# A change to a kernel

A Trainium2 kernel in Tile for eight cores. Each change is traced through the code before it is run; then its result is given, and at the end why.

## The inputs

From the reference program:

~~~python
D_MODEL = 1024
BATCH = 1
SEQ = 256
DEPTH = 2
N_META = 16
HG_HEADS = 8
HG_DK = 128
HG_DV = D_MODEL // HG_HEADS
HG_DIM_K = HG_HEADS * HG_DK
HG_DIM_V = HG_HEADS * HG_DV
CHUNK = 16
PAD_FRONT = (-N_META) % CHUNK
CONV_DIM = D_MODEL
CONV_WIDTH = 31
D_FF = 2816
N_EXPERTS = 8
TOP_K = 2
D_FF_EXPERT = 3584
N_DENSE = (DEPTH + 1) // 2
N_MOE = DEPTH // 2
DN_ALPHA = (2 * DEPTH) ** 0.25
DN_BETA = (8 * DEPTH) ** -0.25
LN_EPS = 1e-5
RMS_EPS = 1e-6
OFF_Q = 0
OFF_F = OFF_Q + HG_DIM_K
OFF_I = OFF_F + HG_DIM_K
OFF_OG = OFF_I + HG_DIM_V
OFF_CV = OFF_OG + HG_DIM_V
OFF_CG = OFF_CV + CONV_DIM
OFF_GA = OFF_CG + CONV_DIM
OFF_GB = OFF_GA + D_MODEL
IN_COLS = OFF_GB + D_MODEL
kernel_name = "hgrn2_conformer_gated_moe_deepnorm"
~~~

## The kernel

This version passes the check below. Parts that the changes do not touch are left out, as marked.

~~~python
from concourse import mybir
import concourse.bass as bass
import numpy as np
import ml_dtypes
BF = mybir.dt.bfloat16
F32 = mybir.dt.float32
F16 = mybir.dt.float16
I32 = mybir.dt.int32
ALU = mybir.AluOpType
AF = mybir.ActivationFunctionType
AX = mybir.AxisListType
G8 = [list(range(8))]
T = 272
TP = 288
ALPHA = 4.0 ** 0.25
LN_EPS = 1e-5
RMS_EPS = 1e-6
def input_shard_spec():
    A = ("core_a", "core_b", "hbm")
    return {
        "lower_bounds": (None, A),
        "hg_norm_g": (None, A),
# ... lines 23 to 36 left out
def _consts(nc):
# ... lines 38 to 45 left out
    mm = np.tile(m, (4, 1, 1))
# ... lines 47 to 62 left out
    iota = np.tile(np.arange(512, dtype=np.float16)[None], (128, 1))
    ci = nc.inline_tensor(iota, name="ciota")
    return cb, pack.shape[1], ci
def kernel(tc, ins, outs):
    nc = tc.nc
    out = outs[0]
    PE, V, S, P, SY = nc.tensor, nc.vector, nc.scalar, nc.gpsimd, nc.sync
# ... lines 70 to 72 left out
    def dep(ins_from, ins_to):
        tc.add_manual_dep(ins_from.ins, ins_to.ins.name, mybir.DependencyInfo(mybir.DependencyClass.Sync, mybir.DependencyReason.DATA), reason="pace")
    def bcast(outs_ins):
        with tc.collective(replica_groups=G8, shared_outs=[o for o, _, _, _ in outs_ins], sems=len(outs_ins)) as cc:
            for i, (o, x, kind, pat) in enumerate(outs_ins):
                cc.remote_dma_broadcast_einops(o, x, remote_sem=cc.sems[i], **{kind: pat})
            for i, (o, x, kind, pat) in enumerate(outs_ins):
                cc.wait_inc(cc.sems[i], 16, acquire=[o])
    OFF_A, OFF_B, OFF_C = 0, 39936, 39936 + 22528
    EXP = 22528
    W_TOTAL = OFF_C + 3 * EXP
    wpool_cm = tc.sbuf_pool(name="wp", bufs=1)
    wp = wpool_cm.__enter__()
    cp_cm = tc.sbuf_pool(name="cp", bufs=1)
    cp = cp_cm.__enter__()
    def wt(name, shape, off):
        return wp.tile(shape, BF, name=name, offset=off)
# ... lines 90 to 98 left out
    MOE = {}
    def moe_tiles():
        offs = {
            0: (OFF_C, OFF_C + 7168, OFF_C + 14336),
            1: (OFF_C + EXP, OFF_C + EXP + 7168, OFF_C + EXP + 14336),
            2: (OFF_C + 2 * EXP, OFF_C + 2 * EXP + 7168, OFF_C + 2 * EXP + 14336),
            3: (OFF_A, OFF_A + 7168, OFF_A + 14336),
            4: (OFF_A + 22528, OFF_A + 22528 + 7168, OFF_B),
        }
        offs[5] = (OFF_B + 8192, OFF_B + 15360, offs[0][2])
        offs[6] = (offs[0][0], offs[0][1], offs[1][2])
        offs[7] = (offs[1][0], offs[1][1], offs[2][2])
        return offs
    moffs = moe_tiles()
    def load_win(l, g):
        return SY.dma_start(
            out=win[l][g][:],
            in_=ins["w_in"][l].rearrange("(k p) (g c) -> p k g c", p=128, g=8)[:, :, g, bass.ds(pid_sp * 128, 128)],
        )
    def load_sq(l, w, name):
        return SY.dma_start(out=w[l][:], in_=ins[name][l].rearrange("(k p) c -> p k c", p=128))
    lay_cm = tc.sbuf_pool(name="lay", bufs=1)
    sb = lay_cm.__enter__()
    pp_cm = tc.psum_pool(name="pp", bufs=1)
    pp = pp_cm.__enter__()
    def bank(tag, bufs, dt=F32):
        return pp.tile([128, 512] if dt == F32 else [128, 1024], dt, name=tag, tag=tag, bufs=bufs)
    def pj(dt=F32):
        return bank("pj", 3, dt)
    def ps(dt=F32):
        return bank("ms", 2, dt)
    xt = [wt(f"xt{i}", [128, 1024], OFF_C + 2 * EXP + 2048 * i) for i in range(3)]
    cbt = cp.tile([128, ncb], BF, name="cbt")
    o = 0
    def take(n):
        nonlocal o
        r = (o, o + n)
        o += n
        return r
    r_id, r_one, r_o128, r_tri, r_hi, r_lo, r_mask, r_blk, r_oc = [take(n) for n in (128, 128, 128, 128, 128, 128, 480, 4, 4)]
    ident = cbt[:, r_id[0]:r_id[1]]
    ones = cbt[:, r_one[0]:r_one[1]]
    o128 = cbt[:, r_o128[0]:r_o128[1]]
    triu = cbt[:, r_tri[0]:r_tri[1]]
    ahi = cbt[:, r_hi[0]:r_hi[1]]
# ... lines 144 to 146 left out
    onescol = cbt[:, r_oc[0]:r_oc[1]]
    SY.dma_start(out=xt[1][:], in_=ins["x"][0, 0:128, :])
    S.dma_start(out=xt[2][:], in_=ins["x"][0, 128:256, :])
    SY.dma_start(out=xt[0][0:16, :], in_=ins["meta_tokens"][:, :])
    S.dma_start(out=cbt[:], in_=cb[:, :])
    vec = cp.tile([128, 128], BF, name="vec")
    lvec = cp.tile([128, 128], BF, name="lvec")
    V.memset(vec[:], 0.0)
    V.memset(lvec[:], 0.0)
    r = 0
    for nm, n in (("ln_in_g", 8), ("ln_in_b", 8), ("ln1_g", 16), ("ln1_b", 16), ("ln2_g", 16), ("ln2_b", 16)):
        src = ins[nm][:].rearrange("(k p) -> k p", p=128) if n == 8 else ins[nm][:, :].rearrange("l (k p) -> (l k) p", p=128)
        S.dma_start(out=lvec[r:r + n, :], in_=src)
        r += n
    for nm, r0, n in (("lower_bounds", 0, 2), ("hg_norm_g", 2, 2), ("conv_b", 66, 2), ("conv_ln_g", 68, 2), ("conv_ln_b", 70, 2)):
        S.dma_start(out=vec[r0:r0 + n, :], in_=ins[nm][:, :])
    S.dma_start(out=vec[4:66, :], in_=ins["conv_w"][:, :, :].rearrange("l w c -> (l w) c"))
    for g in (1, 0, 5, 4, 2, 3, 6, 7):
        load_win(0, g)
    iota = cp.tile([128, 512], F16, name="iota")
    wr = cp.tile([128, 8, 8], BF, name="wr")
    lng = cp.tile([128, 2, 128], BF, name="lng")
    gob = cp.tile([2, 2, 128], BF, name="gob")
    mhalf = cp.tile([128, 4], F32, name="mhalf")
    V.memset(mhalf[:], -0.5)
    hT = sb.tile([128, 8, TP], BF, name="hT")
    P.memset(hT[:], 0.0)
    Yb = [sb.tile([128, 2, TP], BF, name=f"Y{i}") for i in range(9)]
    F0 = sb.tile([128, TP], F32, name="F0")
    P.memset(Yb[0][:], 0.0)
    P.memset(F0[:], 1.0)
    vt = sb.tile([128, 3, 128], BF, name="vt")
    P.memset(vt[:], 0.0)
    att8 = sb.tile([128, 256], BF, name="att8")
    att00 = sb.tile([128, 32], BF, name="att00")
    att56 = sb.tile([128, 2, 128], BF, name="att56")
# ... lines 183 to 185 left out
    ub = sb.tile([128, 302], BF, name="ub")
    P.memset(ub[:], 0.0)
    x1p = sb.tile([128, TP], BF, name="x1p")
    P.memset(x1p[:], 0.0)
    yp = sb.tile([128, TP], BF, name="yp")
    P.memset(yp[:], 0.0)
    VT = cp.tile([128, 72], F32, name="VT")
    LT = cp.tile([128, 80], F32, name="LT")
    p1 = ps(BF)
    PE.transpose(p1[:, 0:128], lvec[:], ident)
    V.tensor_copy(LT[:], p1[:, 0:80])
    p2 = ps(BF)
    PE.transpose(p2[:, 0:128], vec[:], ident)
    V.tensor_copy(VT[:], p2[:, 0:72])
    lbt = cp.tile([128, 8], F32, name="lbt")
    V.memset(lbt[:, 0:1], 0.0)
    V.tensor_tensor(lbt[:, 2:3], VT[:, 1:2], VT[:, 0:1], ALU.subtract)
    S.activation(lbt[:, 3:4], lbt[:, 2:3], AF.Tanh, scale=0.5)
    V.tensor_scalar(lbt[:, 1:2], lbt[:, 3:4], 0.5, 0.5, ALU.mult, ALU.add)
    lbA = cp.tile([128, 2], F32, name="lbA")
    lbB = cp.tile([128, 2], F32, name="lbB")
    lbC = cp.tile([128, 2], F32, name="lbC")
    V.tensor_scalar(lbA[:], lbt[:, 0:2], 0.5, -0.5, ALU.mult, ALU.add)
    V.tensor_scalar(lbB[:], lbt[:, 0:2], -0.5, 0.5, ALU.mult, ALU.add)
    V.tensor_scalar(lbC[:], lbt[:, 0:2], 0.5, 0.5, ALU.mult, ALU.add)
    for i, (n, c0) in enumerate(((16, 15), (128, 31), (128, 159))):
        st = sb.tile([128, 2, 6], F32, name=f"bst{i}")
        V.bn_stats(st[0:n, 0, :], xt[i][0:n, 0:512])
        V.bn_stats(st[0:n, 1, :], xt[i][0:n, 512:1024])
        mv = sb.tile([128, 4], F32, name=f"mv{i}")
        V.bn_aggr(mv[0:n, 0:2], st[0:n, :, :].rearrange("p a b -> p (a b)"))
        V.tensor_scalar(mv[0:n, 2:3], mv[0:n, 1:2], LN_EPS, None, ALU.add)
        P.tensor_tensor(mv[0:n, 3:4], mv[0:n, 2:3], mhalf[0:n, 0:1], ALU.pow)
        xn = sb.tile([128, 1024], BF, name=f"xn{i}", tag="ev", bufs=3)
        V.tensor_scalar(xn[0:n, :], xt[i][0:n, :], mv[0:n, 0:1], mv[0:n, 3:4], ALU.subtract, ALU.mult)
        pt = pj(BF)
        for k in range(8):
            PE.transpose(pt[:, k * 128:k * 128 + n], xn[0:n, k * 128:(k + 1) * 128], ident[0:n, 0:n])
        for k in range(8):
            if k % 2:
                S.activation(hT[:, k, c0:c0 + n], pt[:, k * 128:k * 128 + n], AF.Identity, scale=LT[:, k:k + 1], bias=LT[:, 8 + k:9 + k])
            else:
                V.tensor_scalar(hT[:, k, c0:c0 + n], pt[:, k * 128:k * 128 + n], LT[:, k:k + 1], LT[:, 8 + k:9 + k], ALU.mult, ALU.add)
    gbx = []
    for j, (gc, bc) in enumerate(((16, 32), (48, 64))):
        t = cp.tile([128, 8, 2], BF, name=f"gbx{j}")
# ... lines 232 to 234 left out
    gown = cp.tile([128, 4], F32, name="gown")
    V.tensor_copy(gown[:, 0:1], LT[:, 16:24][:, bass.ds(pid_v, 1)])
    V.tensor_copy(gown[:, 1:2], LT[:, 48:56][:, bass.ds(pid_v, 1)])
    V.tensor_scalar(gown[:, 2:4], gown[:, 0:2], 0.5, None, ALU.mult)
    diag = [None, None]
    def build_diag(l):
        d = sb.tile([128, 31, 128], BF, name=f"diag{l}", tag="diag")
        for j in range(31):
            P.tensor_scalar(d[:, j, :], ident, VT[:, 4 + 31 * l + j:5 + 31 * l + j], 0.5, ALU.mult, ALU.mult)
        diag[l] = d
    build_diag(0)
    BLK = ((0, 128), (32, 160), (160, 288))
    CB = ((0, 32), (32, 160), (160, 288))
    def tokstats(x288, name):
        sq = sb.tile([128, TP], BF, name=f"sq{name}", tag="sq", bufs=2)
        S.activation(sq[:], x288, AF.Square)
        p = ps()
        for b, (a, z) in enumerate(BLK):
            PE.matmul(p[:, b:b + 1], x288[:, a:z], onescol[:, 1:2], start=True, stop=True)
        for b, (a, z) in enumerate(BLK):
            PE.matmul(p[:, 3 + b:4 + b], sq[:, a:z], onescol[:, 1:2], start=True, stop=True)
        st = sb.tile([128, 6], F32, name=f"st{name}", tag="st", bufs=2)
        V.tensor_copy(st[:], p[:, 0:6])
        return st
    def coef(sg, name):
        s = sb.tile([128, 6], F32, name=f"s{name}", tag="cfs", bufs=2)
        V.tensor_reduce(s[:], sg[:].rearrange("p r f -> p f r"), AX.X, ALU.add)
        nmu = sb.tile([128, 3], F32, name=f"nmu{name}", tag="cfm", bufs=2)
        V.tensor_scalar(nmu[:], s[:, 0:3], -1.0, None, ALU.mult)
        v = sb.tile([128, 3], F32, name=f"v{name}", tag="cfv", bufs=2)
        V.tensor_tensor(v[:], nmu[:], s[:, 0:3], ALU.mult)
        V.tensor_tensor(v[:], v[:], s[:, 3:6], ALU.add)
        V.tensor_scalar(v[:], v[:], 0.0, LN_EPS, ALU.max, ALU.add)
        rstd = sb.tile([128, 3], F32, name=f"rstd{name}", tag="cfr", bufs=2)
        P.tensor_tensor(rstd[:], v[:], mhalf[:, 0:3], ALU.pow)
        return nmu, v, rstd
    def diagmm(p, col, name):
        dg = sb.tile([128, TP], BF, name=f"dg{name}", tag="dg", bufs=2)
        for b, (a, z) in enumerate(CB):
            V.tensor_scalar(dg[:, a:z], ident[:, 0:z - a], col[:, b:b + 1], None, ALU.mult)
            PE.matmul(p[:, a:z], ones, dg[:, a:z], start=True, stop=True)
    def ln_aux(sg, name):
        nmu, v, rstd = coef(sg, name)
        pR = ps()
        diagmm(pR, rstd, name)
        ms = sb.tile([128, 3, 2], BF, name=f"ms{name}", tag="cfms", bufs=2)
        V.tensor_copy(ms[:, :, 0], nmu[:])
        V.tensor_tensor(ms[:, :, 1], v[:], rstd[:], ALU.mult)
        pM = ps()
        for b, (a, z) in enumerate(CB):
            PE.matmul(pM[0:2, a:z], ms[:, b, :], ident[:, 0:z - a], start=True, stop=True)
        rs = sb.tile([128, TP], F32, name=f"rs{name}", tag="rs")
        V.tensor_copy(rs[:], pR[:, 0:TP])
        rows = sb.tile([2, TP], BF, name=f"rows{name}", tag="rows")
        S.activation(rows[:], pM[0:2, 0:TP], AF.Copy)
        return rs, rows, rstd
    def rank_rows(parts, gb, dst):
        for w, c, n in parts:
            p = ps()
            for k in range(8):
                PE.matmul(p[0:2, 0:n], gb[:, k, :], w[:, k, 0:n], start=(k == 0), stop=(k == 7))
            S.activation(dst[0:2, c:c + n], p[0:2, 0:n], AF.Copy)
    def own_res(src, lnx, j, name, want):
        p = ps()
        rs, rows, _ = lnx
        PE.matmul(p[:, 0:T], gob[0:2, j, :], rows[0:2, 15:15 + T], start=True, stop=True)
        t = sb.tile([128, T], F32, name=f"own{name}", tag="own")
        V.tensor_tensor(t[:], src, p[:, 0:T], ALU.add)
        V.tensor_tensor(t[:], t[:], rs[:, 15:15 + T], ALU.mult)
        return t
    def layer_mix(l, aux, emit):
        def main(g, stop):
            p = pj()
            for k in range(8):
                PE.matmul(p[:, 0:T], win[l][g][:, k, :], hT[:, k, 15:15 + T], start=(k == 0), stop=(stop and k == 7))
            return p
        lnx = None
        plain = aux is None
        def rank(p, g):
            if not plain:
                PE.matmul(p[:, 0:T], rk1[0:2, g * 128:g * 128 + 128], lnx[1][0:2, 15:15 + T], start=False, stop=True)
        def zev(p, nm):
            if plain:
                return p[:, 0:T]
            z = sb.tile([128, T], BF, name=f"z{nm}{l}", tag="z", bufs=3)
            V.tensor_tensor(z[:], p[:, 0:T], lnx[0][:, 15:15 + T], ALU.mult)
            return z[:]
# ... lines 322 to 329 left out
        th = sb.tile([128, T], F32, name=f"th{l}", tag="th")
# ... lines 331 to 334 left out
        tg = sb.tile([128, T], BF, name=f"tg{l}", tag="tg")
# ... lines 336 to 339 left out
        hres = sb.tile([128, T], F32, name=f"hres{l}", tag="hres")
        hown = sb.tile([128, T], BF, name=f"hown{l}", tag="hown")
# ... lines 342 to 344 left out
        pc = ps()
        def conv(a, z):
            for j in range(a, z):
                PE.matmul(pc[:, 0:T], diag[l][:, j, :], ub[:, j:j + T], start=(j == 0), stop=(j == 30))
        ad = bank("ad", 1)
        tots = [F0]
        for lv in range(5):
            B = 1 << lv
# ... lines 353 to 355 left out
            tt = sb.tile([128, n // 2], F32, name=f"tot{l}_{lv}", tag=f"tot{lv}")
# ... lines 357 to 364 left out
        def level(lv):
            Y = Yb[lv]
            for j in range(9):
                if j == 0:
                    d = ad[0:32, 320 + 32 * lv:352 + 32 * lv]
                else:
                    a, jj = (j - 1) // 4, (j - 1) % 4
                    d = ad[32 * jj:32 * jj + 32, lv * 64 + a * 32:lv * 64 + a * 32 + 32]
                PE.matmul(d, Y[:, 1, 32 * j:32 * j + 32], Y[:, 0, 32 * j:32 * j + 32], start=True, stop=True)
        conv(0, 12)
        level(0)
        conv(12, 18)
        level(1)
        conv(18, 24)
        level(2)
        conv(24, 31)
        level(3)
        S.activation(yp[:, 15:15 + T], pc[:, 0:T], AF.Identity, bias=VT[:, 66 + l:67 + l])
        pvt = pj()
        for i, (c, z) in enumerate(CB):
            n = z - c
            for k in range(8):
                PE.matmul(pvt[0:n, i * 128:i * 128 + 128], hT[:, k, c:z], win[l][2][:, k, :], start=(k == 0), stop=(plain and k == 7))
            if not plain:
                PE.matmul(pvt[0:n, i * 128:i * 128 + 128], lnx[1][0:2, c:z], rk1[0:2, 256:384], start=False, stop=True)
            if plain:
                S.activation(vt[0:n, i, :], pvt[0:n, i * 128:i * 128 + 128], AF.Copy)
            else:
                S.activation(vt[0:n, i, :], pvt[0:n, i * 128:i * 128 + 128], AF.Copy, scale=lnx[2][0:n, i:i + 1])
        level(4)
        st = tokstats(yp[:], f"c{l}")
        Y5, Y6, Y7, Y8 = Yb[5], Yb[6], Yb[7], Yb[8]
        t5 = tots[5]
        t6 = sb.tile([128, 4], F32, name=f"t6{l}", tag="t6")
        t7 = sb.tile([128, 2], F32, name=f"t7{l}", tag="t7")
        t5v = t5[:, 1:9].rearrange("p (n h) -> p n h", h=2)
        t6v = t6[:].rearrange("p (n h) -> p n h", h=2)
        def upd(Y, Yn, B, tot, kk=True):
            n = 256 // B
            tv = tot.rearrange("p (n h) -> p n h", h=2)
            Yv = Y[:, :, 32:288].rearrange("p s (n h b) -> p s n h b", h=2, b=B)
            Ynv = Yn[:, :, 32:288].rearrange("p s (n h b) -> p s n h b", h=2, b=B)
            if kk:
                V.tensor_tensor(Ynv[:, 1, :, 0], Yv[:, 1, :, 0], tv[:, :, 1:2].to_broadcast([128, n // 2, B]), ALU.mult)
                S.activation(Ynv[:, 1, :, 1], Yv[:, 1, :, 1], AF.Copy)
            V.tensor_tensor(Ynv[:, 0, :, 1], Yv[:, 0, :, 1], tv[:, :, 0:1].to_broadcast([128, n // 2, B]), ALU.mult)
            S.activation(Ynv[:, 0, :, 0], Yv[:, 0, :, 0], AF.Copy)
        ab = bank("ab", 1)
        V.tensor_tensor(t6[:], t5v[:, :, 0], t5v[:, :, 1], ALU.mult)
# ... lines 414 to 417 left out
        sgc = sb.tile([128, 8, 6], F32, name=f"sgc{l}", tag="sgc")
        evc = sb.tile([128, 8, T], BF, name=f"evc{l}", tag="ev", bufs=3)
        evo = sb.tile([128, 8, T], BF, name=f"evo{l}", tag="ev", bufs=3)
        with tc.collective(replica_groups=G8, shared_outs=[sgc[:], evc[:], evo[:]], sems=3) as cc:
            cc.remote_dma_broadcast_einops(sgc[:], st[:], remote_sem=cc.sems[0], repeat="R p f -> S p R f")
            emit("conv", None)
            for a in range(2):
                for jj in (0, 2):
                    j = 1 + 4 * a + jj
                    PE.matmul(ab[32 * jj:32 * jj + 32, 32 * a:32 * a + 32], Y5[:, 1, 32 * j:32 * j + 32], Y5[:, 0, 32 * j + 32:32 * j + 64], start=True, stop=True)
            for a in range(2):
                c = 32 + 128 * a
                PE.matmul(ab[0:64, 64 + 64 * a:128 + 64 * a], Y6[:, 1, c:c + 64], Y6[:, 0, c + 64:c + 128], start=True, stop=True)
            adm = sb.tile([128, 320], BF, name=f"adm{l}", tag="adm")
            V.tensor_tensor(adm[:], ad[:, 0:320], mask[:, 0:320], ALU.mult)
            adc = sb.tile([128, 64], F32, name=f"adc{l}", tag="adc")
            V.tensor_reduce(adc[:], adm[:].rearrange("p (l x) -> p x l", l=5), AX.X, ALU.add)
            attD = sb.tile([128, 2, 4, 32], BF, name=f"attD{l}", tag="attD")
# ... lines 436 to 441 left out
            adm0 = sb.tile([32, 160], BF, name=f"adm0{l}", tag="adm0")
            V.tensor_tensor(adm0[:], ad[0:32, 320:480], mask[0:32, 320:480], ALU.mult)
            adc0 = sb.tile([32, 32], F32, name=f"adc0{l}", tag="adc0")
# ... lines 445 to 448 left out
            og = sb.tile([128, T], BF, name=f"og{l}", tag="og")
            S.activation(og[:], zev(pog, "o"), AF.Silu)
            V.tensor_scalar(og[:], og[:], VT[:, 2 + l:3 + l], None, ALU.mult)
            PE.matmul(ab[:, 192:320], Y7[:, 1, 32:160], Y7[:, 0, 160:288], start=True, stop=True)
            ac = ps()
            PE.matmul(ac[0:32, 0:256], Y5[:, 1, 0:32], Y8[:, 0, 32:288], start=True, stop=True)
            S.activation(att56[0:32, :, 32:64], ab[0:32, 0:64].rearrange("p (a q) -> p a q", a=2), AF.Copy)
            S.activation(att56[64:96, :, 96:128], ab[64:96, 0:64].rearrange("p (a q) -> p a q", a=2), AF.Copy)
            S.activation(att56[0:64, :, 64:128], ab[0:64, 64:192].rearrange("p (a q) -> p a q", a=2), AF.Copy)
            att7 = sb.tile([128, 128], BF, name=f"att7{l}", tag="att7")
            S.activation(att7[:], ab[:, 192:320], AF.Copy)
            S.activation(att8[0:32, :], ac[0:32, 0:256], AF.Copy)
            po = bank("po", 1)
            mm = [
                (po[:, 32:288], vt[:, 0, :], att8[:]),
                (po[:, 0:32], vt[:, 0, :], att00[:]),
                (po[:, 32:160], vt[:, 1, :], att56[:, 0, :]),
                (po[:, 160:288], vt[:, 2, :], att56[:, 1, :]),
                (po[:, 160:288], vt[:, 1, :], att7[:]),
                (po[:, 32:160], vt[:, 1, :], attD[:, 0].rearrange("p a b -> p (a b)")),
                (po[:, 160:288], vt[:, 2, :], attD[:, 1].rearrange("p a b -> p (a b)")),
            ]
            for i, (d, a, b) in enumerate(mm):
                PE.matmul(d, a, b, start=(i == 0), stop=(i == len(mm) - 1), skip_group_check=True)
            osq = sb.tile([128, TP], BF, name=f"osq{l}", tag="osq")
            S.activation(osq[:], po[:, 0:TP], AF.Square)
            pr = ps()
            for b, (a, z) in enumerate(BLK):
                PE.matmul(pr[:, b:b + 1], osq[:, a:z], o128[:, 0:1], start=True, stop=True)
            rv = sb.tile([128, 3], F32, name=f"rv{l}", tag="rv")
            V.tensor_scalar(rv[:], pr[:, 0:3], RMS_EPS, None, ALU.add)
            rr = sb.tile([128, 3], F32, name=f"rr{l}", tag="rr")
            P.tensor_tensor(rr[:], rv[:], mhalf[:, 0:3], ALU.pow)
            pog2 = sb.tile([128, T], BF, name=f"pg2{l}", tag="pg2")
            V.tensor_tensor(pog2[:], po[:, 16:288], og[:], ALU.mult)
            pga = main(6, plain)
            rank(pga, 6)
            pgb = main(7, plain)
# ... lines 487 to 489 left out
            nmr = sb.tile([128, 3], F32, name=f"nmr{l}", tag="nmr")
            pR, pN = ps(), ps()
            diagmm(pR, rstd, f"cr{l}")
            V.tensor_tensor(nmr[:], nmu[:], rstd[:], ALU.mult)
            diagmm(pN, nmr, f"cn{l}")
            yn = sb.tile([128, T], F32, name=f"yn{l}", tag="yn")
            V.tensor_tensor(yn[:], yp[:, 15:15 + T], pR[:, 15:15 + T], ALU.mult)
            V.tensor_tensor(yn[:], yn[:], pN[:, 15:15 + T], ALU.add)
            oyc = sb.tile([128, T], BF, name=f"oyc{l}", tag="oyc")
            S.activation(oyc[:], yn[:], AF.Silu, scale=VT[:, 68 + l:69 + l], bias=VT[:, 70 + l:71 + l])
            cc.remote_dma_broadcast_einops(evc[:], oyc[:], remote_sem=cc.sems[1], repeat="R p f -> S p R f")
            pRo = ps()
            diagmm(pRo, rr, f"rr{l}")
            oyo = sb.tile([128, T], BF, name=f"oyo{l}", tag="oyo")
            i_o = V.tensor_tensor(oyo[:], pog2[:], pRo[:, 16:288], ALU.mult)
            cc.remote_dma_broadcast_einops(evo[:], oyo[:], remote_sem=cc.sems[2], repeat="R p f -> S p R f")
            emit("o", i_o)
            tga = sb.tile([128, T], BF, name=f"tga{l}", tag="tga")
            S.activation(tga[:], zev(pga, "a"), AF.Tanh, scale=0.5)
            tgb = sb.tile([128, T], BF, name=f"tgb{l}", tag="tgb")
            S.activation(tgb[:], zev(pgb, "b"), AF.Tanh, scale=0.5)
            cc.wait_inc(cc.sems[1], 16, acquire=[evc[:]])
            cc.wait_inc(cc.sems[2], 16, acquire=[evo[:]])
# ... lines 513 to 517 left out
        if plain:
            hresg = sb.tile([128, T], F32, name=f"hresg{l}", tag="hresg")
            V.tensor_scalar(hresg[:], hres[:], gown[:, 0:1], None, ALU.mult)
        pyc, py = pj(), pj()
# ... lines 522 to 525 left out
        mx = sb.tile([128, T], BF, name=f"mx{l}", tag="mx")
        mx2 = sb.tile([128, T], BF, name=f"mxb{l}", tag="mxb")
        V.scalar_tensor_tensor(mx2[:], tgb[:], 1.0, pyc[:, 0:T], ALU.add, ALU.mult)
        V.scalar_tensor_tensor(mx[:], tga[:], 1.0, py[:, 0:T], ALU.add, ALU.mult)
        mix = sb.tile([128, T], BF, name=f"mix{l}", tag="mix")
        i_m = V.tensor_tensor(mix[:], mx[:], mx2[:], ALU.add)
        ev2 = sb.tile([128, 8, T], BF, name=f"ev2{l}", tag="ev", bufs=3)
# ... lines 533 to 538 left out
        if plain:
            xg = sb.tile([128, T], BF, name=f"xg{l}", tag="xg")
# ... lines 541 to 544 left out
    def gather_x(xg, st, name):
        sg = sb.tile([128, 8, 6], F32, name=f"sg{name}", tag="sg")
        bcast([(hT[:, :, 15:15 + T], xg[:], "repeat", "R p f -> S p R f"), (sg[:], st[:], "repeat", "R p f -> S p R f")])
        return sg
    def chain(anchor, fns):
        first = True
        for f in fns:
            i = f()
            if first and anchor is not None:
                dep(anchor, i)
            first = False
    def sl_ffn(w, name, a, z):
        return lambda: SY.dma_start(out=w[:, a:z, :], in_=ins[name][0].rearrange("(k p) f -> p k f", p=128)[:, a:z, :])
    moe_t = {}
    def moe_parts(e):
        og_, ou_, od_ = moffs[e]
        def gu(key, off, src, a, z):
            def f():
                if (key, e) not in moe_t:
                    moe_t[(key, e)] = wt(f"m{key}{e}", [128, 8, 448], off)
                t = moe_t[(key, e)]
                return SY.dma_start(out=t[:, a:z, :], in_=ins[src][0, e].rearrange("(k p) f -> p k f", p=128)[:, a:z, :])
            return f
        def d1():
            moe_t[("d", e)] = wt(f"md{e}", [128, 4, 1024], od_)
            V.memset(moe_t[("d", e)][0:64, 3, :], 0.0)
            return SY.dma_start(out=moe_t[("d", e)][:, 0:2, :], in_=ins["moe_w_down"][0, e, 0:256].rearrange("(b p) d -> p b d", p=128))
        def d2():
            SY.dma_start(out=moe_t[("d", e)][:, 2, :], in_=ins["moe_w_down"][0, e, 256:384])
            i = SY.dma_start(out=moe_t[("d", e)][64:128, 3, :], in_=ins["moe_w_down"][0, e, 384:448])
            MOE[e] = (moe_t[("g", e)], moe_t[("u", e)], moe_t[("d", e)])
            return i
        G = [gu("g", og_, "moe_w_gate", 0, 4), gu("g", og_, "moe_w_gate", 4, 8)]
        U = [gu("u", ou_, "moe_w_up", 0, 4), gu("u", ou_, "moe_w_up", 4, 8)]
        return G, U, [d1, d2]
    MP = [moe_parts(e) for e in range(8)]
    L0rest = [lambda: load_sq(0, wcv, "w_conv_out"), lambda: load_sq(0, whg, "w_hg_out"), lambda: load_sq(0, wou, "w_out")]
    FF = [sl_ffn(fg, "ffn_w_gate", 0, 4), sl_ffn(fg, "ffn_w_gate", 4, 8), sl_ffn(fu, "ffn_w_up", 0, 4), sl_ffn(fu, "ffn_w_up", 4, 8)]
    def fd1():
        return SY.dma_start(out=fd[:, 0:2, :], in_=ins["ffn_w_down"][0, 0:256].rearrange("(b p) d -> p b d", p=128))
    def fd2():
        return SY.dma_start(out=fd[0:96, 2, :], in_=ins["ffn_w_down"][0, 256:352])
    W1 = [(lambda g=g: load_win(1, g)) for g in (1, 0, 5, 4, 2, 3, 6, 7)]
    W1 += [lambda: load_sq(1, wcv, "w_conv_out"), lambda: load_sq(1, whg, "w_hg_out"), lambda: load_sq(1, wou, "w_out")]
    def gobl():
        for j, (a, b) in enumerate((("ln1_g", "ln1_b"), ("ln2_g", "ln2_b"))):
            SY.dma_start(out=gob[0:1, j, :], in_=ins[a][0:1, bass.ds(pid_sp * 128, 128)])
            i = SY.dma_start(out=gob[1:2, j, :], in_=ins[b][0:1, bass.ds(pid_sp * 128, 128)])
        return i
    chain(None, L0rest)
    def emit0(k, i):
        if k == "conv":
            chain(i, [gobl] + FF[0:2])
        elif k == "o":
            chain(i, FF[2:4])
        elif k == "mix":
            chain(i, [fd1, fd2])
        elif k == "x1":
            chain(i, W1[0:6])
    _, _, x1, xg = layer_mix(0, None, emit0)
    st1 = tokstats(x1p[:], "l0")
    sg1 = gather_x(xg, st1, "a0")
    build_diag(1)
    rkf = sb.tile([2, 704], BF, name="rkf", tag="rk")
    rank_rows([(fg, 0, 352), (fu, 352, 352)], gbx[0], rkf)
    FB = ((0, 128), (128, 128), (256, 96))
    act = sb.tile([128, 3, T], BF, name="fact")
    fp = {}
    def fmain(w, wi, b):
        c, n = FB[b]
        p = pj()
        for k in range(8):
            PE.matmul(p[0:n, 0:T], w[:, k, c:c + n], hT[:, k, 15:15 + T], start=(k == 0), stop=False)
        fp[(wi, b)] = p
    def frank(wi, b):
        c, n = FB[b]
        PE.matmul(fp[(wi, b)][0:n, 0:T], rkf[0:2, wi * 352 + c:wi * 352 + c + n], lnf[1][0:2, 15:15 + T], start=False, stop=True)
    def fev(b):
        c, n = FB[b]
        zg = sb.tile([128, T], BF, name=f"zg{b}", tag="z", bufs=3)
        V.tensor_tensor(zg[0:n, :], fp[(0, b)][0:n, 0:T], lnf[0][0:n, 15:15 + T], ALU.mult)
        sgl = sb.tile([128, T], BF, name=f"sgl{b}", tag="sgl", bufs=2)
        S.activation(sgl[0:n, :], zg[0:n, :], AF.Silu)
        V.tensor_tensor(act[0:n, b, :], sgl[0:n, :], fp[(1, b)][0:n, 0:T], ALU.mult)
    fmain(fg, 0, 0)
    fmain(fu, 1, 0)
    fmain(fg, 0, 1)
    lnf = ln_aux(sg1, "a0")
    frank(0, 0)
    frank(1, 0)
    frank(0, 1)
    fev(0)
# ... lines 637 to 645 left out
    h1res = sb.tile([128, T], F32, name="h1res", tag="hres")
    V.tensor_scalar(h1res[:], hfull[:], ALPHA, None, ALU.mult)
    h1resg = sb.tile([128, T], F32, name="h1resg", tag="hresg")
    V.tensor_scalar(h1resg[:], h1res[:], gown[:, 1:2], None, ALU.mult)
    rsg = sb.tile([128, T], F32, name="rsg")
    V.tensor_scalar(rsg[:], lnf[0][:, 15:15 + T], gown[:, 1:2], None, ALU.mult)
    part = sb.tile([128, 8, T], BF, name="part", tag="ev", bufs=3)
    for m in range(8):
        pd = pj()
        for b, n in enumerate((128, 128, 96)):
            PE.matmul(pd[:, 0:T], fd[0:n, b, m * 128:m * 128 + 128], act[0:n, b, :], start=(b == 0), stop=(b == 2))
        if m % 2:
            i_p = S.activation(part[:, m, :], pd[:, 0:T], AF.Copy)
        else:
            V.tensor_copy(part[:, m, :], pd[:, 0:T])
    chain(i_p, W1[6:9])
    rp = sb.tile([128, 8, T], BF, name="rp", tag="ev", bufs=3)
    bcast([(rp[:], part[:], "rearrange", "R p S f -> S p R f")])
    px = pj()
    for r in range(8):
        PE.matmul(px[:, 0:T], ident, rp[:, r, :], start=(r == 0), stop=(r == 7))
    t2 = sb.tile([128, T], F32, name="t2", tag="own")
    V.tensor_tensor(t2[:], px[:, 0:T], rsg[:], ALU.mult)
    xg2 = sb.tile([128, T], BF, name="xg2", tag="xg")
    i_x2 = V.tensor_tensor(xg2[:], t2[:], h1resg[:], ALU.add)
    chain(i_x2, W1[9:11])
    t3 = sb.tile([128, T], F32, name="t3", tag="own2")
    V.tensor_tensor(t3[:], px[:, 0:T], lnf[0][:, 15:15 + T], ALU.mult)
    V.tensor_tensor(x1p[:, 15:15 + T], t3[:], h1res[:], ALU.add)
    st2 = tokstats(x1p[:], "l0b")
    sg2 = gather_x(xg2, st2, "b0")
    rk1 = sb.tile([2, 1024], BF, name="rk1", tag="rk")
    rank_rows([(win[1][g], g * 128, 128) for g in range(8)], gbx[1], rk1)
    def emit1(k, i):
        if k == "conv":
            S.dma_start(out=iota[:], in_=ci[:, :])
            S.dma_start(out=wr[:], in_=ins["moe_router"][0].rearrange("(k p) e -> p k e", p=128))
            SY.dma_start(out=lng[:, 0, :], in_=ins["ln1_g"][1:2, bass.ds(pid_sp * 128, 128)].partition_broadcast(128))
            SY.dma_start(out=lng[:, 1, :], in_=ins["ln1_b"][1:2, bass.ds(pid_sp * 128, 128)].partition_broadcast(128))
            chain(i, MP[0][0] + MP[0][1])
        elif k == "o":
            chain(i, MP[0][2] + MP[1][0])
        elif k == "mix":
            chain(i, MP[1][1] + MP[1][2])
    hown, ev2, x1, _ = layer_mix(1, lambda: ln_aux(sg2, "b0"), emit1)
    for e in (2, 3, 4):
        for q in MP[e]:
            chain(None, q)
    chain(None, MP[5][0] + MP[5][1])
    wrg = cp.tile([128, 8, 10], BF, name="wrg")
    wrb = cp.tile([128, 8, 8], BF, name="wrb")
    P.memset(wrg[:], 1.0)
    for k in range(8):
        V.tensor_scalar(wrg[:, k, 0:8], wr[:, k, :], LT[:, 24 + k:25 + k], None, ALU.mult)
        V.tensor_scalar(wrb[:, k, :], wr[:, k, :], LT[:, 40 + k:41 + k], None, ALU.mult)
    pGB = ps()
    for k in range(8):
        PE.matmul(pGB[:, 0:8], ones, wrg[:, k, 0:8], start=(k == 0), stop=(k == 7))
    for k in range(8):
        PE.matmul(pGB[:, 8:16], ones, wrb[:, k, :], start=(k == 0), stop=(k == 7))
    GB = cp.tile([128, 16], F32, name="GB")
    V.tensor_copy(GB[:], pGB[:, 0:16])
    wrown = cp.tile([128, 10], BF, name="wrown")
    V.tensor_copy(wrown[:], wrg[:, bass.ds(pid_v, 1), :].rearrange("p a e -> p (a e)"))
    ptm = ps()
    for i in range(2):
        c = 16 + 128 * i
        for r in range(8):
            PE.matmul(ptm[:, i * 128:i * 128 + 128], ev2[:, r, c:c + 128], wou[1][:, r, :], start=(r == 0), stop=False)
        for n_, q in enumerate((ahi, ahi, alo, alo)):
            PE.matmul(ptm[:, i * 128:i * 128 + 128], hown[:, c:c + 128], q, start=False, stop=(n_ == 3))
    x1m = cp.tile([128, 2, 128], BF, name="x1m")
    S.activation(x1m[:].rearrange("p a b -> p (a b)"), ptm[:, 0:256], AF.Copy, scale=0.5)
    x1sq = sb.tile([128, T], BF, name="x1sq", tag="sq2")
    S.activation(x1sq[:], x1[:], AF.Square)
    plg = ps()
    for i in range(2):
        c = 16 + 128 * i
        PE.matmul(plg[:, 10 * i:10 * i + 9], x1[:, c:c + 128], wrown[:, 0:9], start=True, stop=True)
        PE.matmul(plg[:, 10 * i + 9:10 * i + 10], x1sq[:, c:c + 128], wrown[:, 9:10], start=True, stop=True)
    lgp = cp.tile([128, 20], F32, name="lgp")
    V.tensor_copy(lgp[:], plg[:, 0:20])
    pp_cm.__exit__(None, None, None)
    lay_cm.__exit__(None, None, None)
    mp_cm = tc.sbuf_pool(name="moe", bufs=1)
    mp = mp_cm.__enter__()
    pq_cm = tc.psum_pool(name="pq", bufs=1)
    pq = pq_cm.__enter__()
    def qs(dt=F32):
        return pq.tile([128, 512] if dt == F32 else [128, 1024], dt, name="qs", tag="qs", bufs=4)
    evm = mp.tile([128, 8, 2, 128], BF, name="evm", tag="tB")
    evl = mp.tile([128, 8, 20], F32, name="evl")
    bcast([(evl[:], lgp[:], "repeat", "R p f -> S p R f"), (evm[:], x1m[:], "repeat", "R p a f -> S p R a f")])
    lsum = mp.tile([128, 20], F32, name="lsum")
    V.tensor_reduce(lsum[:], evl[:].rearrange("p r f -> p f r"), AX.X, ALU.add)
    lv = lsum[:].rearrange("p (i f) -> p i f", i=2)
    mu = mp.tile([128, 2], F32, name="mu")
    V.tensor_scalar(mu[:], lv[:, :, 8], 1 / 1024.0, None, ALU.mult)
    mu2 = mp.tile([128, 2], F32, name="mu2")
    V.tensor_tensor(mu2[:], mu[:], mu[:], ALU.mult)
    rstd = mp.tile([128, 2], F32, name="rstd")
    V.scalar_tensor_tensor(rstd[:], lv[:, :, 9], 1 / 1024.0, mu2[:], ALU.mult, ALU.subtract)
    V.tensor_scalar(rstd[:], rstd[:], 0.0, LN_EPS, ALU.max, ALU.add)
    P.tensor_tensor(rstd[:], rstd[:], mhalf[:, 0:2], ALU.pow)
    lg = mp.tile([128, 2, 8], F32, name="lg")
    tmp = mp.tile([128, 2, 8], F32, name="tmp")
    top = mp.tile([128, 2, 8], F32, name="top")
    sm = mp.tile([128, 2, 8], BF, name="sm")
    s1 = mp.tile([128, 2, 8], F32, name="s1")
    w12 = mp.tile([128, 2, 2], F32, name="w12")
# ... lines 756 to 762 left out
    df = mp.tile([128, 2], F32, name="df")
    V.tensor_tensor(df[:], top[:, :, 0], top[:, :, 1], ALU.subtract)
    S.activation(df[:], df[:], AF.Tanh, scale=0.5)
    V.tensor_scalar(w12[:, :, 0], df[:], 0.5, 0.5, ALU.mult, ALU.add)
    V.tensor_scalar(w12[:, :, 1], df[:], -0.5, 0.5, ALU.mult, ALU.add)
    pr = qs()
# ... lines 769 to 773 left out
    cn = mp.tile([128, 24], F32, name="cn")
    V.tensor_copy(cn[:], pr[:, 0:24])
    zz = mp.tile([128, 8], F32, name="zz")
    V.memset(zz[:], 1.0)
    cum = mp.tile([128, 8], F32, name="cum")
    V.tensor_tensor_scan(cum[:], zz[:], cn[:, 16:24], 0.0, ALU.mult, ALU.add)
    strt = mp.tile([128, 8], F32, name="strt")
    V.tensor_tensor(strt[:], cum[:], cn[:, 16:24], ALU.subtract)
    reg = mp.tile([1, 16], I32, name="reg")
    V.tensor_scalar(reg[:, 0:8], cn[0:1, 16:24], 1.0, None, ALU.max)
    V.tensor_copy(reg[:, 8:16], strt[0:1, :])
    pos = mp.tile([128, 2, 8], F32, name="pos")
    pp12 = mp.tile([128, 2, 2], F32, name="pp12")
    xn = mp.tile([128, 2, 1024], BF, name="xnm", tag="tC")
    S3 = mp.tile([128, 3, 2, 512], BF, name="S3", tag="tD")
# ... lines 789 to 801 left out
    Xs = mp.tile([128, 8, 768], BF, name="Xs", tag="tA")
# ... lines 803 to 811 left out
    SgT = mp.tile([128, 4, 256], BF, name="SgT")
# ... lines 813 to 819 left out
    res = mp.tile([128, 2, 128], F32, name="res")
# ... lines 821 to 827 left out
    yT = mp.tile([128, 8, 768], BF, name="yT")
    sgb = [mp.tile([128, 256], F32, name=f"sgb{i}") for i in range(2)]
    acts = [mp.tile([128, 4, 256], BF, name=f"acts{i}", tag=f"acts{i}") for i in range(2)]
    pgu = [pq.tile([128, 512], F32, name=f"pgu{i}") for i in range(2)]
    pdn = [pq.tile([128, 512], F32, name=f"pdn{i}") for i in range(2)]
# ... lines 833 to 838 left out
    for e in range(8):
# ... lines 840 to 844 left out
        xe = mp.tile([128, 8, 256], BF, name=f"xe{e}", tag="xe", bufs=2)
# ... lines 846 to 881 left out
    ry = mp.tile([128, 8, 512], BF, name="ry", tag="tA")
# ... lines 883 to 887 left out
    ysum = mp.tile([128, 4, 128], BF, name="ysum")
# ... lines 889 to 893 left out
    x2m = mp.tile([128, 2, 128], BF, name="x2m")
    V.scalar_tensor_tensor(x2m[:].rearrange("p a b -> p (a b)"), res[:].rearrange("p a b -> p (a b)"), ALPHA, pf[:, 0:256], ALU.mult, ALU.add)
    evf = mp.tile([128, 8, 2, 128], BF, name="evf", tag="tC")
    bcast([(evf[:], x2m[:], "repeat", "R p a f -> S p R a f")])
    xfa = mp.tile([128, 2, 8, 128], BF, name="xfa", tag="tB")
    g2 = mp.tile([128, 2, 1024], BF, name="g2", tag="tD")
    SY.dma_start(out=g2[:, 0, :], in_=ins["ln2_g"][1:2, :].partition_broadcast(128))
    SY.dma_start(out=g2[:, 1, :], in_=ins["ln2_b"][1:2, :].partition_broadcast(128))
    for i in range(2):
        xf = xfa[:, i]
        st = mp.tile([128, 2, 6], F32, name=f"fst{i}")
        V.tensor_copy(xf, evf[:, :, i, :])
        V.bn_stats(st[:, 0, :], xf[:, 0:4].rearrange("p a b -> p (a b)"))
        V.bn_stats(st[:, 1, :], xf[:, 4:8].rearrange("p a b -> p (a b)"))
        mv = mp.tile([128, 4], F32, name=f"fmv{i}")
        V.bn_aggr(mv[:, 0:2], st[:].rearrange("p a b -> p (a b)"))
        V.tensor_scalar(mv[:, 2:3], mv[:, 1:2], LN_EPS, None, ALU.add)
        P.tensor_tensor(mv[:, 3:4], mv[:, 2:3], mhalf[:, 0:1], ALU.pow)
        yo = mp.tile([128, 1024], BF, name=f"yo{i}", tag=f"acts{i}")
        V.tensor_scalar(yo[:], xf.rearrange("p a b -> p (a b)"), mv[:, 0:1], mv[:, 3:4], ALU.subtract, ALU.mult)
        V.tensor_tensor(yo[:], yo[:], g2[:, 0, :], ALU.mult)
        V.tensor_tensor(yo[:], yo[:], g2[:, 1, :], ALU.add)
        SY.dma_start(out=out[0, i * 128:i * 128 + 128, :], in_=yo[:])
    pq_cm.__exit__(None, None, None)
    mp_cm.__exit__(None, None, None)
    cp_cm.__exit__(None, None, None)
    wpool_cm.__exit__(None, None, None)
~~~

## The check

Each version is built for the chip and then run in the instruction-level simulator with its race detector on. The run must end, and the outputs must be finite and agree with the reference within bounds. A version can fail by a data race, a semaphore race, a deadlock, NaN or inf, wrong values, a read of memory that it has not written, or a refusal by the build. The simulator fills memory that was never written with NaN and refuses most reads of bytes that still belong to an earlier tile. Tile gives a tile its slot at its first write; tiles of one tag take their slots in the order in which the code first writes them, while other ready work may be reordered; a deadlock over slots is found when the kernel is built. The race detector takes semaphore waits and drains, with what follows from them, as order. Queue order serves between TensorE's matmuls and transposes, except in the row-tile case below; on another engine it does not order a compute instruction's write after an earlier compute instruction's read, whatever the distance. It also counts as data races, when nothing orders them, two engines on one PSUM bank and 32-partition quadrant, reads included; two matmuls from different row tiles of one tiling mode into one bank and quadrant; and two Pool instructions in which different Q7 cores both read or both write the same 16 partitions, the cores being counted from each operand's start partition. A wait on an engine's compute instruction covers its earlier compute instructions. Most reads of SBUF or PSUM bytes last written under another tensor's name are refused, padding included.

## Change 1, to the kernel above

~~~diff
--- before.py
+++ after.py
@@ -156,11 +156,11 @@
     r = 0
     for nm, n in (("ln_in_g", 8), ("ln_in_b", 8), ("ln1_g", 16), ("ln1_b", 16), ("ln2_g", 16), ("ln2_b", 16)):
         src = ins[nm][:].rearrange("(k p) -> k p", p=128) if n == 8 else ins[nm][:, :].rearrange("l (k p) -> (l k) p", p=128)
-        S.dma_start(out=lvec[r:r + n, :], in_=src)
+        P.dma_start(out=lvec[r:r + n, :], in_=src)
         r += n
     for nm, r0, n in (("lower_bounds", 0, 2), ("hg_norm_g", 2, 2), ("conv_b", 66, 2), ("conv_ln_g", 68, 2), ("conv_ln_b", 70, 2)):
-        S.dma_start(out=vec[r0:r0 + n, :], in_=ins[nm][:, :])
-    S.dma_start(out=vec[4:66, :], in_=ins["conv_w"][:, :, :].rearrange("l w c -> (l w) c"))
+        P.dma_start(out=vec[r0:r0 + n, :], in_=ins[nm][:, :])
+    P.dma_start(out=vec[4:66, :], in_=ins["conv_w"][:, :, :].rearrange("l w c -> (l w) c"))
     for g in (1, 0, 5, 4, 2, 3, 6, 7):
         load_win(0, g)
     iota = cp.tile([128, 512], F16, name="iota")
@@ -191,6 +191,8 @@
     P.memset(yp[:], 0.0)
     VT = cp.tile([128, 72], F32, name="VT")
     LT = cp.tile([128, 80], F32, name="LT")
+    man_cm = tc.manual_schedule(engines={mybir.EngineType.Pool, mybir.EngineType.SP})
+    man_cm.__enter__()
     p1 = ps(BF)
     PE.transpose(p1[:, 0:128], lvec[:], ident)
     V.tensor_copy(LT[:], p1[:, 0:80])
@@ -208,6 +210,19 @@
     V.tensor_scalar(lbA[:], lbt[:, 0:2], 0.5, -0.5, ALU.mult, ALU.add)
     V.tensor_scalar(lbB[:], lbt[:, 0:2], -0.5, 0.5, ALU.mult, ALU.add)
     V.tensor_scalar(lbC[:], lbt[:, 0:2], 0.5, 0.5, ALU.mult, ALU.add)
+    diag = [None, None]
+    VTh = cp.tile([128, 62], F32, name="VTh")
+    V.tensor_scalar(VTh[:], VT[:, 4:66], 0.5, None, ALU.mult)
+    def build_diag(l, npool):
+        d = sb.tile([128, 31, 128], BF, name=f"diag{l}", tag="diag")
+        for j in range(31):
+            c = VTh[:, 31 * l + j:31 * l + j + 1]
+            if j < npool:
+                P.tensor_scalar(d[:, j, :], ident, c, None, ALU.mult)
+            else:
+                S.activation(d[:, j, :], ident, AF.Copy, scale=c)
+        diag[l] = d
+    build_diag(0, 16)
     for i, (n, c0) in enumerate(((16, 15), (128, 31), (128, 159))):
         st = sb.tile([128, 2, 6], F32, name=f"bst{i}")
         V.bn_stats(st[0:n, 0, :], xt[i][0:n, 0:512])
@@ -236,13 +251,6 @@
     V.tensor_copy(gown[:, 0:1], LT[:, 16:24][:, bass.ds(pid_v, 1)])
     V.tensor_copy(gown[:, 1:2], LT[:, 48:56][:, bass.ds(pid_v, 1)])
     V.tensor_scalar(gown[:, 2:4], gown[:, 0:2], 0.5, None, ALU.mult)
-    diag = [None, None]
-    def build_diag(l):
-        d = sb.tile([128, 31, 128], BF, name=f"diag{l}", tag="diag")
-        for j in range(31):
-            P.tensor_scalar(d[:, j, :], ident, VT[:, 4 + 31 * l + j:5 + 31 * l + j], 0.5, ALU.mult, ALU.mult)
-        diag[l] = d
-    build_diag(0)
     BLK = ((0, 128), (32, 160), (160, 288))
     CB = ((0, 32), (32, 160), (160, 288))
     def tokstats(x288, name):
@@ -254,8 +262,8 @@
         for b, (a, z) in enumerate(BLK):
             PE.matmul(p[:, 3 + b:4 + b], sq[:, a:z], onescol[:, 1:2], start=True, stop=True)
         st = sb.tile([128, 6], F32, name=f"st{name}", tag="st", bufs=2)
-        V.tensor_copy(st[:], p[:, 0:6])
-        return st
+        i = V.tensor_copy(st[:], p[:, 0:6])
+        return st, i
     def coef(sg, name):
         s = sb.tile([128, 6], F32, name=f"s{name}", tag="cfs", bufs=2)
         V.tensor_reduce(s[:], sg[:].rearrange("p r f -> p f r"), AX.X, ALU.add)
@@ -392,7 +400,7 @@
             else:
                 S.activation(vt[0:n, i, :], pvt[0:n, i * 128:i * 128 + 128], AF.Copy, scale=lnx[2][0:n, i:i + 1])
         level(4)
-        st = tokstats(yp[:], f"c{l}")
+        st, i_st = tokstats(yp[:], f"c{l}")
         Y5, Y6, Y7, Y8 = Yb[5], Yb[6], Yb[7], Yb[8]
         t5 = tots[5]
         t6 = sb.tile([128, 4], F32, name=f"t6{l}", tag="t6")
@@ -420,7 +428,7 @@
         evo = sb.tile([128, 8, T], BF, name=f"evo{l}", tag="ev", bufs=3)
         with tc.collective(replica_groups=G8, shared_outs=[sgc[:], evc[:], evo[:]], sems=3) as cc:
             cc.remote_dma_broadcast_einops(sgc[:], st[:], remote_sem=cc.sems[0], repeat="R p f -> S p R f")
-            emit("conv", None)
+            emit("conv", i_st)
             for a in range(2):
                 for jj in (0, 2):
                     j = 1 + 4 * a + jj
@@ -470,17 +478,6 @@
             ]
             for i, (d, a, b) in enumerate(mm):
                 PE.matmul(d, a, b, start=(i == 0), stop=(i == len(mm) - 1), skip_group_check=True)
-            osq = sb.tile([128, TP], BF, name=f"osq{l}", tag="osq")
-            S.activation(osq[:], po[:, 0:TP], AF.Square)
-            pr = ps()
-            for b, (a, z) in enumerate(BLK):
-                PE.matmul(pr[:, b:b + 1], osq[:, a:z], o128[:, 0:1], start=True, stop=True)
-            rv = sb.tile([128, 3], F32, name=f"rv{l}", tag="rv")
-            V.tensor_scalar(rv[:], pr[:, 0:3], RMS_EPS, None, ALU.add)
-            rr = sb.tile([128, 3], F32, name=f"rr{l}", tag="rr")
-            P.tensor_tensor(rr[:], rv[:], mhalf[:, 0:3], ALU.pow)
-            pog2 = sb.tile([128, T], BF, name=f"pg2{l}", tag="pg2")
-            V.tensor_tensor(pog2[:], po[:, 16:288], og[:], ALU.mult)
             pga = main(6, plain)
             rank(pga, 6)
             pgb = main(7, plain)
@@ -498,6 +495,17 @@
             oyc = sb.tile([128, T], BF, name=f"oyc{l}", tag="oyc")
             S.activation(oyc[:], yn[:], AF.Silu, scale=VT[:, 68 + l:69 + l], bias=VT[:, 70 + l:71 + l])
             cc.remote_dma_broadcast_einops(evc[:], oyc[:], remote_sem=cc.sems[1], repeat="R p f -> S p R f")
+            osq = sb.tile([128, TP], BF, name=f"osq{l}", tag="osq")
+            S.activation(osq[:], po[:, 0:TP], AF.Square)
+            pr = ps()
+            for b, (a, z) in enumerate(BLK):
+                PE.matmul(pr[:, b:b + 1], osq[:, a:z], o128[:, 0:1], start=True, stop=True)
+            rv = sb.tile([128, 3], F32, name=f"rv{l}", tag="rv")
+            V.tensor_scalar(rv[:], pr[:, 0:3], RMS_EPS, None, ALU.add)
+            rr = sb.tile([128, 3], F32, name=f"rr{l}", tag="rr")
+            P.tensor_tensor(rr[:], rv[:], mhalf[:, 0:3], ALU.pow)
+            pog2 = sb.tile([128, T], BF, name=f"pg2{l}", tag="pg2")
+            V.tensor_tensor(pog2[:], po[:, 16:288], og[:], ALU.mult)
             pRo = ps()
             diagmm(pRo, rr, f"rr{l}")
             oyo = sb.tile([128, T], BF, name=f"oyo{l}", tag="oyo")
@@ -591,20 +599,18 @@
             SY.dma_start(out=gob[0:1, j, :], in_=ins[a][0:1, bass.ds(pid_sp * 128, 128)])
             i = SY.dma_start(out=gob[1:2, j, :], in_=ins[b][0:1, bass.ds(pid_sp * 128, 128)])
         return i
-    chain(None, L0rest)
     def emit0(k, i):
         if k == "conv":
-            chain(i, [gobl] + FF[0:2])
+            chain(i, [gobl] + L0rest)
         elif k == "o":
+            chain(i, FF[0:2])
+        elif k == "mix":
             chain(i, FF[2:4])
-        elif k == "mix":
-            chain(i, [fd1, fd2])
         elif k == "x1":
-            chain(i, W1[0:6])
+            chain(i, [fd1, fd2] + W1[0:4])
     _, _, x1, xg = layer_mix(0, None, emit0)
-    st1 = tokstats(x1p[:], "l0")
+    st1, _ = tokstats(x1p[:], "l0")
     sg1 = gather_x(xg, st1, "a0")
-    build_diag(1)
     rkf = sb.tile([2, 704], BF, name="rkf", tag="rk")
     rank_rows([(fg, 0, 352), (fu, 352, 352)], gbx[0], rkf)
     FB = ((0, 128), (128, 128), (256, 96))
@@ -630,6 +636,7 @@
     fmain(fu, 1, 0)
     fmain(fg, 0, 1)
     lnf = ln_aux(sg1, "a0")
+    build_diag(1, 18)
     frank(0, 0)
     frank(1, 0)
     frank(0, 1)
@@ -658,7 +665,7 @@
             i_p = S.activation(part[:, m, :], pd[:, 0:T], AF.Copy)
         else:
             V.tensor_copy(part[:, m, :], pd[:, 0:T])
-    chain(i_p, W1[6:9])
+    chain(i_p, W1[4:5])
     rp = sb.tile([128, 8, T], BF, name="rp", tag="ev", bufs=3)
     bcast([(rp[:], part[:], "rearrange", "R p S f -> S p R f")])
     px = pj()
@@ -668,11 +675,11 @@
     V.tensor_tensor(t2[:], px[:, 0:T], rsg[:], ALU.mult)
     xg2 = sb.tile([128, T], BF, name="xg2", tag="xg")
     i_x2 = V.tensor_tensor(xg2[:], t2[:], h1resg[:], ALU.add)
-    chain(i_x2, W1[9:11])
+    chain(i_x2, W1[5:11])
     t3 = sb.tile([128, T], F32, name="t3", tag="own2")
     V.tensor_tensor(t3[:], px[:, 0:T], lnf[0][:, 15:15 + T], ALU.mult)
     V.tensor_tensor(x1p[:, 15:15 + T], t3[:], h1res[:], ALU.add)
-    st2 = tokstats(x1p[:], "l0b")
+    st2, _ = tokstats(x1p[:], "l0b")
     sg2 = gather_x(xg2, st2, "b0")
     rk1 = sb.tile([2, 1024], BF, name="rk1", tag="rk")
     rank_rows([(win[1][g], g * 128, 128) for g in range(8)], gbx[1], rk1)
@@ -682,16 +689,13 @@
             S.dma_start(out=wr[:], in_=ins["moe_router"][0].rearrange("(k p) e -> p k e", p=128))
             SY.dma_start(out=lng[:, 0, :], in_=ins["ln1_g"][1:2, bass.ds(pid_sp * 128, 128)].partition_broadcast(128))
             SY.dma_start(out=lng[:, 1, :], in_=ins["ln1_b"][1:2, bass.ds(pid_sp * 128, 128)].partition_broadcast(128))
-            chain(i, MP[0][0] + MP[0][1])
+            chain(i, MP[0][0])
         elif k == "o":
-            chain(i, MP[0][2] + MP[1][0])
+            chain(i, MP[0][1])
         elif k == "mix":
-            chain(i, MP[1][1] + MP[1][2])
+            chain(i, MP[0][2])
     hown, ev2, x1, _ = layer_mix(1, lambda: ln_aux(sg2, "b0"), emit1)
-    for e in (2, 3, 4):
-        for q in MP[e]:
-            chain(None, q)
-    chain(None, MP[5][0] + MP[5][1])
+    tc.no_sync_barrier()
     wrg = cp.tile([128, 8, 10], BF, name="wrg")
     wrb = cp.tile([128, 8, 8], BF, name="wrb")
     P.memset(wrg[:], 1.0)
@@ -724,7 +728,7 @@
         PE.matmul(plg[:, 10 * i:10 * i + 9], x1[:, c:c + 128], wrown[:, 0:9], start=True, stop=True)
         PE.matmul(plg[:, 10 * i + 9:10 * i + 10], x1sq[:, c:c + 128], wrown[:, 9:10], start=True, stop=True)
     lgp = cp.tile([128, 20], F32, name="lgp")
-    V.tensor_copy(lgp[:], plg[:, 0:20])
+    i_lg = V.tensor_copy(lgp[:], plg[:, 0:20])
     pp_cm.__exit__(None, None, None)
     lay_cm.__exit__(None, None, None)
     mp_cm = tc.sbuf_pool(name="moe", bufs=1)
@@ -736,6 +740,10 @@
     evm = mp.tile([128, 8, 2, 128], BF, name="evm", tag="tB")
     evl = mp.tile([128, 8, 20], F32, name="evl")
     bcast([(evl[:], lgp[:], "repeat", "R p f -> S p R f"), (evm[:], x1m[:], "repeat", "R p a f -> S p R a f")])
+    for e in (1, 2, 3, 4):
+        for q in MP[e]:
+            chain(i_lg if (e == 1 and q is MP[e][0]) else None, q)
+    chain(None, MP[5][0] + MP[5][1])
     lsum = mp.tile([128, 20], F32, name="lsum")
     V.tensor_reduce(lsum[:], evl[:].rearrange("p r f -> p f r"), AX.X, ALU.add)
     lv = lsum[:].rearrange("p (i f) -> p i f", i=2)
@@ -914,6 +922,7 @@
         V.tensor_tensor(yo[:], yo[:], g2[:, 0, :], ALU.mult)
         V.tensor_tensor(yo[:], yo[:], g2[:, 1, :], ALU.add)
         SY.dma_start(out=out[0, i * 128:i * 128 + 128, :], in_=yo[:])
+    man_cm.__exit__(None, None, None)
     pq_cm.__exit__(None, None, None)
     mp_cm.__exit__(None, None, None)
     cp_cm.__exit__(None, None, None)
~~~

### Trace

1. Hunks in order.
   (a) The `lvec` and `vec` loads move from the S queue to the P queue.
   (b) `tc.manual_schedule` opens over Pool and SP after the `LT` allocation.
   (c) `build_diag(l, npool)` moves before the input layer norm, with a new tile `VTh` [128,62] F32. Pool writes slices j < npool and ScalarE the rest. The `diag` tag keeps one slot.
   (d) `tokstats` also returns its last instruction. `emit("conv", i_st)` gets an anchor.
   (e) `osq`, `pr`, `rv`, `rr`, `pog2` move below the `evc` broadcast (PSUM tags `ms` and `po`).
   (f) `L0rest`, `FF`, `fd`, `W1`, `MP` loads are re-spread.
   (g) `build_diag(1, 18)` moves after `ln_aux(sg1, ...)`.
   (h) `tc.no_sync_barrier()` is added. Experts 1 to 5 now load after the `evl`/`evm` broadcast, anchored on `i_lg`.
   (i) The manual region closes before the pools exit.

2. Hunk (a): are the Pool DMAs legal, and is all of `lvec` written before its transpose? The Trainium skill says a cast needs the GpSimd path and a transpose the HWDGE path; these are plain copies that ran on S, so neither restriction bites. `V.memset(lvec[:], 0.0)` covers all rows. The loads fill 8+8+16·4 = 80 rows, r = 0, 8, 16, 32, 48, 64, and `LT` takes 80 columns. In `vec`, rows 0–1, 2–3, 4–65, 66–71 fill 72, matching `VT`. Each DMA follows the memset through its tile dependency.

3. Hunk (c), indices. `VTh` copies `VT[:, 4:66]` times 0.5, 62 columns. For l=0, j=0 the column is 0 (old `VT` column 4); j=15 is Pool's last; j=16 is ScalarE's first; j=30 is column 30. For l=1, j=0 is column 31 (old 35), j=17 is Pool's last, j=30 is column 61, the final one. All 31 slices are written in both layers. Halving first in fp32 changes nothing beyond rounding.

4. Hunk (c), operands. `S.activation(d[:, j, :], ident, AF.Copy, scale=c)` has a [128,1] fp32 pointer scale, which ACTIVATE accepts; the kernel's `vt` evacuation has the same form. Pool reads `ident` and `VTh` in SBUF from partition 0, so every Q7 core keeps its own partitions. Does `VTh` have its writer first? `V.tensor_scalar(VTh[:], VT[:, 4:66], ...)` precedes both builds and reads the `VT` filled from `p2`.

5. Hunk (g): can the ScalarE slices of `diag1` overwrite `diag0` while the layer-0 convolution reads it? Tag `diag` has one slot, so `diag1`'s first write waits for `diag0`'s release, which depends on all 31 matmuls of `conv`. Those finish before `yp`, well before `sg1`. No `conv` of layer 1 is issued until `layer_mix(1, ...)`, after the build. Both ends are ordered.

6. Hunk (e): does the move break a PSUM slot order? Tag `ms` has two slots. The visible sequence was `ac`, `pr`, `pR`, `pN`, `pRo`; it is now `ac`, `pR`, `pN`, `pr`, `pRo`. `pR` is read by the first `yn`, `pN` by the second. `pr` takes `pR`'s slot once that read ends, and `rv` reads it; `pRo` takes `pN`'s slot. None of these reads needs a later `ms` tile, so no cycle forms. `po` has one slot, used once per layer; its two readers, `osq` on ScalarE and `pog2` on VectorE, share a bank, and Tile's bank tracking serialises such a pair.

7. Are the moved reads still before their use? `rr` feeds `diagmm(pRo, rr, ...)`, `pog2` feeds `oyo`; both are defined just above. `rstd` and `nmu` for `diagmm(pR, rstd, ...)` come from left-out lines 487–489, which stay before them. The moved block takes no data from the `evc` broadcast, though `rr` stands behind it in Pool's manual order, and that broadcast waits on nothing in the block.

8. Hunk (f): is every load issued exactly once, before its reader? `L0rest` goes at layer 0's "conv", before the output projections. `FF[0:2]` at "o" and `FF[2:4]` at "mix" precede `rank_rows`. `fd1, fd2` at "x1" precede the `pd` matmuls. `W1` is 0:4, 4:5, 5:11, eleven entries; `W1[5:11]` precedes `rank_rows` on `win[1]`. Expert 0 comes as G, U, D in layer 1, experts 1–4 in the later loop, then G and U of 5. `V.memset` of rows 0:64 in `d1` and the DMA of rows 64:128 still fill block 3. The "x1" call lies in left-out lines 541–544; the passing code issued its loads there too, under the same key.

9. Are weight bytes overwritten early? Expert 4's down tile sits at `OFF_B` to +8192, expert 5's gate and up at +8192 to +22528. The sizes fit layer 1's weights there: eight projections and three squares of 2048 bytes are 22528. Their last reader printed is the `ptm` loop with `wou[1]`, which now lies earlier in the code than these loads. The move therefore lengthens the gap. Expert 2 lands over `xt`, which is consumed in the prologue.

10. Hunk (b): can fixed Pool and SP order produce a cycle? An instruction then waits only for operations earlier in the code, unless a slot or anchor points forward. The anchors, `i_st`, `i_o`, `i_p`, `i_x2`, `i_lg` among them, are made before the DMAs that `dep` ties them to; by `tc.add_manual_dep(ins_from.ins, ins_to.ins.name, ...)` the anchor waits for the DMA, so these edges point forward. With `gobl` first in the chain, the edge reaches its fourth DMA only; it guards no data. Tag `ev` (three slots) runs xn0–2, evc0, evo0, ev20, part, rp, evc1, evo1, ev21; each third predecessor ends before its successor's collective opens in code order.

11. Cross-core: each core issues `sgc`, `evc`, `evo` sends and then waits on `sems[1]` and `sems[2]`. The moved block sits between two sends and needs no remote data beyond what preceded it, so every core reaches its sends. In the tail, the expert loads follow the whole `bcast`, including its waits. An SP load held on a weight release does not stand before the `evl`/`evm` sends in the code there.

12. Names and space. `tokstats` now returns a pair, and every printed caller unpacks it: `st, i_st`, `st1, _`, `st2, _`. `build_diag` has two printed calls, both with two arguments. `VTh` adds 248 bytes per partition; the total cannot be formed with tiles left out. Nothing printed sets `manual_schedule` and `no_sync_barrier` against a dependency.

13. Weighing: no printed line gives a fault. The riskiest new access is ScalarE writing `diag1` beside Pool in the single `diag` slot, closed by `tag="diag"` with its release on the layer-0 convolution. The remaining doubt is fixed Pool and SP order around left-out lines in the expert loop. The forecast is a pass, with a deadlock as the main alternative.

Verdict before the run: it passes the check (chance of passing: 73 in 100).

### Result

The version passed the check.

## Why change 1 passed

A near version deadlocked:

~~~text
concourse.bass_interp.DeadlockException: Deadlock detected!
Tile mu5_1608 (needed by I-1609, InstDMACopy from kernel.py::574) is waiting for a slot of tag 'offset=55296 bytes=7168 bufs=1 align_bytes=32' of pool 'wp' (bufs=1); live tiles on the bytes of that tag's free slots: wou1_125.
If tiles on the same bytes must be live at the same time, give one of them other bytes, for example with offset= or a larger ring window.
Core 0, ins I-1610, InstDMACopy from kernel.py::574 deadlocked waiting for instruction I-1609, InstDMACopy from kernel.py::574 to start in instruction I-1610
[cut]
~~~

From that version to this one:

~~~diff
--- before.py
+++ after.py
@@ -696,8 +696,4 @@
             chain(i, MP[0][2])
     hown, ev2, x1, _ = layer_mix(1, lambda: ln_aux(sg2, "b0"), emit1)
-    for e in (1, 2, 3, 4):
-        for q in MP[e]:
-            chain(None, q)
-    chain(None, MP[5][0] + MP[5][1])
     tc.no_sync_barrier()
     wrg = cp.tile([128, 8, 10], BF, name="wrg")
@@ -733,5 +729,5 @@
         PE.matmul(plg[:, 10 * i + 9:10 * i + 10], x1sq[:, c:c + 128], wrown[:, 9:10], start=True, stop=True)
     lgp = cp.tile([128, 20], F32, name="lgp")
-    V.tensor_copy(lgp[:], plg[:, 0:20])
+    i_lg = V.tensor_copy(lgp[:], plg[:, 0:20])
     pp_cm.__exit__(None, None, None)
     lay_cm.__exit__(None, None, None)
@@ -745,4 +741,8 @@
     evl = mp.tile([128, 8, 20], F32, name="evl")
     bcast([(evl[:], lgp[:], "repeat", "R p f -> S p R f"), (evm[:], x1m[:], "repeat", "R p a f -> S p R a f")])
+    for e in (1, 2, 3, 4):
+        for q in MP[e]:
+            chain(i_lg if (e == 1 and q is MP[e][0]) else None, q)
+    chain(None, MP[5][0] + MP[5][1])
     lsum = mp.tile([128, 20], F32, name="lsum")
     V.tensor_reduce(lsum[:], evl[:].rearrange("p r f -> p f r"), AX.X, ALU.add)
~~~

The fault lay in the weight bytes of pool `wp`. `moffs` puts expert 5's up tile at `OFF_B + 15360`, which is 39936 + 15360 = 55296, for 8·448·2 = 7168 bytes. Layer 1's `wou[1]` is live on bytes there until the `ptm` matmuls read it.

The near version put the loads for experts 1 to 4, and the gate and up loads of expert 5, ahead of `tc.no_sync_barrier()`, and `ptm` stands after it. Its message shows `mu5` waiting for a slot with `wou1_125` live, and I-1610 waiting for I-1609 to start. The tile rule that the message enforces is that a tile gets no slot while another is live on its bytes. So `mu5` needed a release that only later code gives. Likely the barrier kept `ptm` from being scheduled ahead of the stuck load.

In this version the loop stands after the `evl`/`evm` broadcast. `ptm` precedes it in the code, so the release needs nothing behind the load. `chain(i_lg if (e == 1 and q is MP[e][0]) else None, q)` also ties the first load to the `lgp` copy.

The passing kernel had the loads before `ptm` too. There SP was under no manual schedule and no barrier stood between, so other ready work could go first.

On a chip. No chip run of this version is shown, and a pass in the simulator leaves that open.

The trace in hindsight. Step 9 decided it: it found `wou[1]`, its `ptm` reader and the new order. Its words "The move therefore lengthens the gap" are false: in the old kernel the loads stood before `ptm`, so the move reversed the order. It asked about early overwriting, while the risk was a slot wait, and step 13 named `diag` as riskiest instead.

Step 11 is false in "and then waits on `sems[1]` and `sems[2]`": `cc.wait_inc` only declares counts here, and later work, such as accesses to `evc` and `evo`, waits. The same holds for "including its waits".

Steps 7 and 8 leaned on left-out lines for `rstd`, `nmu` and the "x1" call; step 9 did so for the offsets of `wou`. The pass settles the doubts about the manual order and the expert loop for the build and simulator.

To carry over. When loads into reused weight bytes sit near a scheduling barrier or in a manually ordered queue, check that the last reader of the old tile stands earlier in the code than the load that takes its slot.
